# A change to a kernel

A Trainium2 kernel in raw Bass. Each change is traced through the code before it is run; then its result is given, and at the end why.

## The inputs

From the reference program:

~~~python
D_MODEL = 1024
BATCH = 1
SEQ = 256
DEPTH = 2
N_A_LAYERS = DEPTH // 2
N_B_LAYERS = DEPTH - N_A_LAYERS
LRU_WIDTH = 1280
LRU_BLOCK = 256
LRU_HEADS = LRU_WIDTH // LRU_BLOCK
CONV_WIDTH = 4
LRU_C = 8.0
N_HEADS = 8
N_KV_HEADS = 4
HEAD_DIM = 128
KV_GROUP = N_HEADS // N_KV_HEADS
MOBA_BLOCK = 256
MOBA_TOPK = 3
Q_CHUNK = 16
REL_BUCKETS = 32
REL_MAX_DIST = 128
D_FF = -(-8 * D_MODEL // (3 * 256)) * 256
RMS_EPS = 1e-6
NEG_INF = -1e30
PLE_DIM = 256
D_MIX = D_MODEL
MLA_HEADS = 8
MLA_NOPE = 64
MLA_ROPE = 32
MLA_V = 64
Q_LORA = 256
KV_LORA = 128
DIL_HEADS = 8
DIL_HEAD_DIM = 64
DIL_CONFIGS = ((128, 1), (512, 4), (2048, 16))
D_FF_2 = 2816
MACARON = 0.5
ROPE_THETA = 10000.0
EPS = 1e-6
Q_BLOCK = 128
NEG = -1e30
N_NORMS = 8
MLA_WIDTH = MLA_HEADS * MLA_V
DIL_WIDTH = DIL_HEADS * DIL_HEAD_DIM
N_IN = Q_LORA + KV_LORA + MLA_ROPE + 3 * DIL_WIDTH
_drawn_inputs = setup_inputs
def setup_inputs(seed=0):
    out = dict(first_inputs(seed))
    for name, value in second_inputs(seed + 1).items():
        if name != "x":
            out[name + "_2"] = value
    return out
def setup_inputs(seed=0):
    import zlib
    import numpy as np
    out = dict(_drawn_inputs(seed))
    spreads = {}
    factors = {'norm_mix': 8.0,
     'norm_ffn': 6.23,
     'lru_b_gates': 8.0,
     'kv_mod_b': 3.214,
     'kv_norm': 8.0,
     'rel_bias': 3.537,
     'q_norm_2': 8.0,
     'kv_norm_2': 4.403,
     'group_out_norm_2': 3.312}
    for name, (base, spread) in spreads.items():
        noise = np.random.default_rng([zlib.crc32(name.encode()), seed]).standard_normal(out[name].shape)
        drawn = base * np.exp(spread * noise) if base else spread * noise
        out[name] = __import__('jax').numpy.asarray(drawn.astype(out[name].dtype))
    for name, factor in factors.items():
        out[name] = (out[name] * factor).astype(out[name].dtype)
    return out
~~~

## The kernel

This version passes the check below. Parts that the changes do not touch are left out, as marked.

~~~python
import math
from contextlib import ExitStack
import numpy as np
import concourse.bass as bass
from concourse import mybir
F32 = mybir.dt.float32
F32R = mybir.dt.float32r
I32 = mybir.dt.int32
ALU = mybir.AluOpType
ACT = mybir.ActivationFunctionType
P = 128
S = 256
D = 1024
CH = D // P
DFF = 2816
FJ = DFF // 256
# ... lines 17 to 19 left out
HEADS = 8
KVH = 4
LAYERS2 = 2
DINNER = 2048
# ... lines 24 to 33 left out
B_LOUT = B_GATE + 3
B_FFN0 = B_LOUT + 5
B_KV = B_FFN0 + 3 * FJ
B_Q = B_KV + 4
# ... lines 38 to 43 left out
M_PLE = M_FFN + 3 * FJ
# ... lines 45 to 47 left out
RING = 3
MOD_GROUPS = 7
MOD_RING = 4
MOD_HALF = DINNER // 2
G_MIX0, G_A0, G_B0, G_KV, G_MIX1, G_A1, G_B1 = range(MOD_GROUPS)
N_MIX0, N_FFN0, N_KV, N_FFN1, N_FIN = range(5)
L_PRE1, L_POST1, L_PREMIX, L_QLAT, L_KVLAT, L_GDIL, L_GMLA, L_POSTMIX, L_PRE2, L_POST2, L_PREPLE, L_POSTPLE = range(12)
NORM_CHUNKS = [CH] * 5 + [8, 8, 8, 2, 1, 4, 4, 8, 8, 8, 8, 8] * LAYERS2
A_MIX0, A_FFN0, A_KV, A_MIX1, A_FFN1 = range(5)
LA_PRE1, LA_PREMIX, LA_QLAT, LA_KVLAT, LA_GDIL, LA_GMLA, LA_PRE2, LA_PREPLE = range(8)
APPLY_CHUNKS = [CH] * 5 + [8, 8, 2, 1, 4, 4, 8, 8] * LAYERS2
# ... lines 59 to 68 left out
    return CH if k in SUM_ALL else 6 if k in SUM_SIX else 0
# ... lines 70 to 86 left out
COL_AT = {}
# ... lines 88 to 91 left out
NCOLS = _n
def build(nc, stream, mods, x_t, cols_d, onehot, rb_t, masks, pos, p_t, out_t):
    scratch = nc.dram_tensor("bias_rows", (HEADS, P, 512), F32, kind="Internal").ap()
    with ExitStack() as ctx:
        def sb(name, shape, dt=F32):
            return ctx.enter_context(nc.sbuf_tensor(name, shape, dt))
        def sem(name):
            return ctx.enter_context(nc.semaphore(name))
        bank = [ctx.enter_context(nc.psum_tensor(f"bank{i}", [P, 512], F32)) for i in range(8)]
# ... lines 101 to 112 left out
        ones = sb("ones", [P, P])
        ident = sb("ident", [P, P])
        cols = sb("cols", [P, NCOLS])
        modc = sb("modc", [P, MOD_GROUPS * 16])
        cs = sb("cs", [P, CH])
        scale1 = sb("scale1", [P, 5 * CH])
# ... lines 119 to 125 left out
        mask = shared[:, 3072:3840].rearrange("p (k s) -> p k s", k=2)
        ptok = shared[:, 3840:4864].rearrange("p (l c s) -> p l c s", l=2, c=2)
        kr_m = shared[:, 4864:5888].rearrange("p (h s) -> p h s", h=4)
        q_dil = shared[:, 6144:8192].rearrange("p (h s) -> p h s", h=HEADS)
# ... lines 130 to 160 left out
        q_nope = area(7424, HEADS, S)
# ... lines 162 to 167 left out
        pos_i = area(4096, S).bitcast(I32)
# ... lines 169 to 184 left out
        def modcol(g, k):
            return modc[:, 16 * g + k:16 * g + k + 1]
        s_cols, s_x, s_rb, s_oh = sem("cols_landed"), sem("x_landed"), sem("rb_landed"), sem("onehot_landed")
        landed = [sem(f"slab_landed{r}") for r in range(RING)]
        mod_landed = [sem(f"mod_landed{r}") for r in range(2 * MOD_RING)]
        s_late = sem("late_landed")
# ... lines 191 to 193 left out
        hi_ready, lo_ready, slab_done = sem("hi_ready"), sem("lo_ready"), sem("slab_done")
# ... lines 195 to 206 left out
        mod_step, mod_red, modc_ready = sem("mod_step"), sem("mod_reduced"), sem("modc_ready")
        acc_zero = sem("acc_zero")
        mod_slots = [v[:, r, h * MOD_HALF:(h + 1) * MOD_HALF] for v in (mod_raw, mod_more) for r in range(2) for h in range(2)]
        def mod_slot(u):
            n = MOD_RING
            return (u % (2 * n), u // (2 * n) + 1) if u < 4 * n else (u % n, u // n - 1)
        def mod_sums(g):
            return mod_third if g == G_A1 else mod_acc[:, g % 2, :]
        scale_ready = sem("scale_ready")
# ... lines 216 to 226 left out
        tr_done, pt_done, pv_done, o_done, oh_done = sem("probs_turned"), sem("probs_t_done"), sem("pv_done"), sem("o_done"), sem("o_hi_done")
        rows_zero, swap_ready = sem("rows_zeroed"), sem("halves_exchanged")
        up_done = sem("latent_up_done")
# ... lines 230 to 235 stand in the diff
        block = ctx.enter_context(nc.Block())
        U_LRU, U_FFN0, U_MOBA, U_FFN1, U_FIN = range(5)
        def u2(l, k):
# ... lines 239 to 241 left out
        def _(sp):
            sp.dma_start(cols[:, :], cols_d).then_inc(s_cols, 16)
            sp.dma_start(x[:, :, :], x_t.rearrange("(c p) s -> p c s", p=P)).then_inc(s_x, 16)
            sp.wait_ge(mod_step, 9)
            for s in range(RING):
                sp.dma_start(raw[:, s, :], stream[s]).then_inc(landed[s], 16)
            with sp.Fori(1, SLABS // RING) as i:
                for r in range(RING):
                    src = stream[bass.ds(i * RING + r, 1)].rearrange("a p n -> p (a n)")
                    split = sp.snap(i * RING + (r - RING + 1))
                    sp.wait_ge(lo_ready, split)
                    sp.dma_start(raw[:, r, :], src).then_inc(landed[r], 16)
# ... lines 254 to 261 left out
        def _(pool):
            def mod_half(u):
                return mods[u // 2][:, u % 2 * MOD_HALF:(u % 2 + 1) * MOD_HALF]
            pool.dma_start(rb_sb[:, :], rb_t).then_inc(s_rb, 16)
            pool.dma_start(onehot_sb[0:33, :], onehot).then_inc(s_oh, 16)
            for u in range(2 * MOD_RING):
                pool.dma_start(mod_slots[u], mod_half(u)).then_inc(mod_landed[u], 16)
# ... lines 269 to 272 left out
                                    pattern=[[-1, P]], channel_multiplier=1)
            nc.gpsimd.memset(ones[:, :], 1.0).then_inc(const_ready, 1)
            for u in range(2 * MOD_RING, 5 * MOD_RING):
# ... lines 276 to 294 stand in the diff
                    if c > 2:
                        pool.wait_ge(sum_step, added)
                    pool.wait_ge(sq_ready, before(NORM_CHUNKS, n) + c + 2)
                    ins = nc.gpsimd.tensor_tensor(out=sq[:, 0:2, :], in0=sq[:, 0:2, :], in1=sq[:, c:c + 2, :], op=ALU.add)
                    if c + 2 < summed(n):
# ... lines 300 to 305 stand in the diff
                pe.matmul(out, w_h, v_h, start=start, stop=False, skip_group_check=True)
                pe.matmul(out, w_h, v_l, start=False, stop=False, skip_group_check=True)
                return pe.matmul(out, w_l, v_h, start=False, stop=stop, skip_group_check=True)
            def weights(s, lo, n):
                return w_hi[:, s % RING, lo:lo + n], w_lo[:, s % RING, lo:lo + n]
            def need_slab(s):
                pe.wait_ge(lo_ready, s + 1)
            def feature_slab(slot, out, chunk_ready=None, m_chunks=2, width=256):
                for c in range(CH):
                    if chunk_ready is not None:
                        pe.wait_ge(nl_ready, chunk_ready + c + 1)
                    for m in range(m_chunks):
# ... lines 318 to 332 stand in the diff
                    return product(bank[4 + m // 2][:, (m % 2) * S:(m % 2 + 1) * S], *weights(slot, k * D + m * P, P),
                                   v_h[:, k, :], v_l[:, k, :], start=(first and k == 0 and m % 2 == 0), stop=(last and k == 1))
                if not last:
                    for k in range(2):
                        for m in range(CH):
                            mm = one(k, m)
                    return mm
                for m in range(CH):
                    for k in range(2):
                        mm = one(k, m)
                    if m in (1, 3, 5):
                        mm.then_inc(bank_done, 1)
                return mm
            def norm_stat(n):
                at, total = norm_at(n), NORM_CHUNKS[n]
                done = before(NORM_CHUNKS, n)
                chunks = list(range(total))
                if summed(n):
                    pe.wait_ge(sum_ready, SUMMED.index(n) + 1)
                    chunks = [0, 1] + chunks[summed(n):]
                for c in chunks:
                    if not summed(n) or c > 1:
                        pe.wait_ge(sq_ready, done + c + 1)
                    mm = pe.matmul(bank[stat_bank(n)][:, 0:S], ones[:, :], sq[:, at + c, :], start=(c == 0), stop=(c == chunks[-1]))
                mm.then_inc(stat_ready, 1)
            def keep_warm(n, b=1):
                for _ in range(n):
                    pe.matmul(bank[b][:, 0:P], ones[:, :], ident[:, :], start=True, stop=True)
            def norm_between(n, first=WARM_BEFORE, then=WARM_AFTER):
                keep_warm(first)
                norm_stat(n)
                keep_warm(then)
            def slab_pair(slots, outs, chunk_ready):
                for c in range(CH):
                    pe.wait_ge(nl_ready, chunk_ready + c + 1)
                    for slot, out in zip(slots, outs):
                        for m in range(2):
                            mm = product(out[:, m * S:(m + 1) * S], *weights(slot, c * 256 + m * P, P), a_hi[:, c, :], a_lo[:, c, :],
                                         start=(c == 0 and m == 0), stop=(c == CH - 1))
                        if c == CH - 1:
                            mm.then_inc(slab_done, 1)
# ... lines 374 to 383 stand in the diff
                    for k, out in enumerate((bank[par], bank[2 + par])):
                        pe.wait_ge(lo_ready, ready + k)
                        if j is not None:
                            pe.wait_ge(hid_done, j + (f0 - 1))
                        feature_slab(slot + k, out, chunk_ready if k == 0 else None).then_inc(slab_done, 1)
                def down(j, ready, slot, par, first=False, last=False):
                    pe.wait_ge(lo_ready, ready)
                    pe.wait_ge(hl_ready, j + (f0 + 1))
                    sums_slab(slot, hid_hi[:, par], hid_lo[:, par], first, last).then_inc(slab_done, 1)
                pe.wait_ge(lo_ready, b + 2)
                slab_pair((b, b + 1), (bank[0], bank[2]), before(APPLY_CHUNKS, ap))
                if stat is not None:
                    norm_stat(stat)
                group(None, b + 3, b + 2, None, 1)
                down(0, b + 5, b + 4, 0, first=True)
                with pe.Fori(0, (FJ - 3) // 2) as k:
                    for h in range(2):
                        group(2 * k + (2 + h), 6 * k + (b + 6 + 3 * h), b + 5 + 3 * h, None, h)
                        down(2 * k + (1 + h), 6 * k + (b + 8 + 3 * h), b + 7 + 3 * h, (1 + h) % 2)
# ... lines 403 to 408 stand in the diff
                def score(k):
                    if k >= 2:
                        pe.wait_ge(sc_done, heads[k] - 1)
                    for t in range(2):
                        out = bank[k % 2][:, 0:P] if t == 0 else bank[k % 2][:, P:384]
                        parts = qk(k, t)
                        for i, (lhs, rhs) in enumerate(parts):
                            mm = pe.matmul(out, lhs, rhs, start=(t == 0 and i == 0), stop=(i == len(parts) - 1), skip_group_check=True)
                    mm.then_inc(qk_done, 1)
                def turn(k):
# ... lines 419 to 422 left out
                    for t in range(3):
                        mm = pe.transpose(bank[2 + k % 2][:, t * P:(t + 1) * P], pr[:, t * P:(t + 1) * P], ident[:, :])
                    mm.then_inc(tr_done, 1)
                def weigh(k):
                    pe.wait_ge(pt_done, heads[k] + 1)
                    lhs, out, gate = pv(k)
                    if gate is not None:
                        pe.wait_ge(o_done, gate)
                    pt = prob_t[:, heads[k] % 2]
                    pe.matmul(out[:, 0:256], lhs(0), pt[:, 0:256], start=True, stop=False, skip_group_check=True)
                    pe.matmul(out[:, 128:256], lhs(1), pt[:, 256:384], start=False, stop=True, skip_group_check=True).then_inc(pv_done, 1)
# ... lines 434 to 450 left out
            pe.wait_ge(row_ev, HEADS)
            pe.wait_ge(mod_step, 14)
# ... lines 453 to 464 left out
            keep_warm(14, 5)
            for hd in range(LHEADS):
# ... lines 467 to 470 left out
                for k in range(2):
# ... lines 472 to 474 left out
                    for c in range(2):
                        for m in range(2):
                            mm = product(bank[b][:, m * S:(m + 1) * S], *weights(s, (hd % 2) * 1024 + c * 512 + k * 256 + m * P, P),
                                         a_hi[:, 2 * hd + c, :], a_lo[:, 2 * hd + c, :], start=(c == 0 and m == 0), stop=(c == 1))
                    mm.then_inc(slab_done if k == 1 and hd in GATE_ENDS else gate_done, 1)
            pe.wait_ge(gates_ready, 2 * LHEADS)
            mod_reduce(G_A0, 2)
            pe.wait_ge(mult_ready, 1)
            keep_warm(10)
            for i in range(LHEADS):
                need_slab(B_LOUT + i)
                pe.wait_ge(zl_ready, i + 1)
# ... lines 487 to 509 stand in the diff
                      lambda k, t: [(q_a[:, k, t * P:(t + 1) * P], k_a[:, k // 2, 0:P * (t + 1)])],
                      lambda k: (lambda kt: v_a[:, kt, (k // 2) * P:(k // 2 + 1) * P], bank[4 + k % 2][:, 0:256], k - 1 if k >= 2 else None))
            for i in range(4):
                need_slab(B_O + i)
                pe.wait_ge(o_done, 2 * i + 2 if i else HEADS)
                sums_slab(B_O + i, a_hi[:, 2 * i:2 * i + 2], a_lo[:, 2 * i:2 * i + 2], i == 0, i == 3).then_inc(slab_done, 1)
                if i == 2:
                    mod_reduce(G_B1, 0)
            norm_between(N_FFN1)
            ffn(1, B_FFN1, A_FFN1)
            norm_between(N_FIN)
            for l in range(LAYERS2):
                ffn(2 + 2 * l, base2(l), apply2(l, LA_PRE1), norm2(l, L_PRE1))
# ... lines 523 to 528 left out
                for i in range(2, 8):
# ... lines 530 to 532 left out
                    if i < 6:
                        mm = feature_slab(b + i, bank[i % 4])
                    else:
                        mm = token_slab(b + i, bank[i % 4])
                    mm.then_inc(slab_done, 1)
                    if i == 3:
                        pe.wait_ge(rstd_ready, norm2(l, L_PREMIX) + 1)
                        for t in range(2):
                            mm = pe.transpose(bank[5][:, t * P:(t + 1) * P], rstd[:, norm2(l, L_PREMIX) % 2, t * P:(t + 1) * P], ident[:, :])
                        mm.then_inc(rturn_done, 1)
# ... lines 543 to 550 left out
                at = before(APPLY_CHUNKS, apply2(l, LA_KVLAT))
                pe.wait_ge(nl_ready, at + 1)
                pe.wait_ge(qkv_dve, d0 + 6)
                lat_h, lat_l = hid_hi[:, 0, 0, :], hid_lo[:, 0, 0, :]
                for k in range(2):
                    if k == 1:
                        pe.wait_ge(qkv_act, c0 + 1)
                    for m in range(2):
                        mm = product(bank[1 + k][:, m * S:(m + 1) * S], *weights(sC, 1024 + (2 * k + m) * P, P), lat_h, lat_l,
                                     start=(m == 0), stop=True)
                    mm.then_inc(up_done, 1)
                for t in range(2):
                    wh, wl = weights(sC, 1024 + 512, 512)
                    tk = slice(t * P, (t + 1) * P)
                    mm = product(bank[4 + t][:, :], lat_h[:, tk], lat_l[:, tk], wh, wl, start=True, stop=True)
                    if t == 0:
                        mm.then_inc(up_done, 1)
                mm.then_inc(slab_done, 1)
                need_slab(sQ)
                at = before(APPLY_CHUNKS, apply2(l, LA_QLAT))
                pe.wait_ge(nl_ready, at + 2)
                pe.wait_ge(qkv_act, c0 + 2)
                for k, out in enumerate((bank[3], bank[6], bank[7], bank[0])):
                    if k == 3:
                        pe.wait_ge(qkv_dve, d0 + 7)
                    for c in range(2):
                        for m in range(2):
                            mm = product(out[:, m * S:(m + 1) * S], *weights(sQ, c * 1024 + (2 * k + m) * P, P),
                                         a_hi[:, 8 + c, :], a_lo[:, 8 + c, :], start=(c == 0 and m == 0), stop=(c == 1))
                    if k < 2:
                        mm.then_inc(up_done, 1)
                mm.then_inc(slab_done, 1)
# ... lines 583 to 597 left out
                pe.wait_ge(o_done, 8 + 8 * l + 8)
# ... lines 599 to 610 left out
                for m in range(CH):
                    for k in range(2):
                        mm = product(bank[4 + m // 2][:, (m % 2) * S:(m % 2 + 1) * S], *weights(base2(l, M_PLE), k * D + m * P, P),
                                     hid_hi[:, 1, k, :], hid_lo[:, 1, k, :], start=(k == 0 and m % 2 == 0), stop=(k == 1))
                mm.then_inc(slab_done, 1)
# ... lines 616 to 626 left out
        def _(act):
            made = [0]
            def split_to(n):
                for s in range(made[0], min(n, SLABS)):
                    act.wait_ge(landed[s % RING], 16 * (s // RING + 1))
                    if s >= RING:
                        act.wait_ge(slab_done, s - RING + 1)
                    act.copy(w_hi[:, s % RING, :], raw[:, s % RING, :]).then_inc(hi_ready, 1)
                made[0] = max(made[0], min(n, SLABS))
            def squares(n, src, ready):
                for c in range(NORM_CHUNKS[n]):
                    ready(c)
                    act.activation(sq[:, norm_at(n) + c, :], src(c), ACT.Square).then_inc(sq_ready, 1)
# ... lines 640 to 647 left out
            def deferred_hi(u, gain):
                for c in range(CH):
                    act.wait_ge(x_ready, CH * u + c + 1)
                    act.activation(a_hi[:, c, :], x[:, c, :], ACT.Copy, scale=gain(c)).then_inc(nh_ready, 1)
                    if c % 2:
                        act.activation(sq[:, c - 1:c + 1, :], x[:, c - 1:c + 1, :], ACT.Square).then_inc(sq_ready, 2)
# ... lines 654 to 662 stand in the diff
                    else:
                        ins = act.activation(out(c), sq[:, c, :], ACT.Identity, bias=shift(c))
                    ins.then_inc(nh_ready, 1)
# ... lines 666 to 671 left out
            def a_out(c):
                return a_hi[:, c, :]
            def ffn(i, b):
                f0 = FJ * i
                def silu(j, par, done):
                    if i >= 2:
                        act.wait_ge(gate_scaled, (j if j is not None else par) + (FJ * (i - 2) + 1))
# ... lines 679 to 681 left out
                    if j is not None:
# ... lines 683 to 689 left out
                def high(count, land, slot):
                    act.wait_ge(landed[slot], land)
                    act.wait_ge(slab_done, count)
                    act.copy(w_hi[:, slot, :], raw[:, slot, :]).then_inc(hi_ready, 1)
# ... lines 694 to 723 left out
            act.activation(cs[:, :], cols[:, COL_AT["c"]:COL_AT["c"] + CH], ACT.Silu).then_inc(cs_ready, 1)
# ... lines 725 to 737 left out
            for i in range(5):
# ... lines 739 to 742 left out
                if i == 2:
                    act.wait_ge(row_ev, HEADS)
# ... lines 745 to 795 left out
            split_to(B_FFN0 + 2)
            x_norm(N_FFN0, U_LRU)
            normed_hi(A_FFN0, a_out, lambda c: modcol(G_A0, CH + c))
            split_to(B_FFN0 + 3)
            ffn(0, B_FFN0)
            split_to(B_KV + 2)
            x_norm(N_KV, U_FFN0)
            normed_hi(A_KV, a_out, lambda c: modcol(G_KV, c))
            split_to(B_KV + 3)
            for i in range(4):
# ... lines 806 to 813 stand in the diff
                skew = bass.AP(tensor=scratch.tensor, offset=255 - P * t, ap=[[511, P], [512 * P, HEADS], [1, n]])
                act.dma_start(bias[:, :, P * t:P * t + n], skew).then_inc(s_bias, 16)
            for i in range(4):
                act.wait_ge(slab_done, B_Q + i + 1)
                act.activation(q_a[:, 2 * i:2 * i + 2, :], bank[i][:, :].rearrange("p (c s) -> p c s", c=2), ACT.Copy,
                               scale=P ** -0.5).then_inc(qkv_act, 1)
                split_to(min(B_Q + i + 4, B_Q + 5))
            def attention(heads, copy_out=None, norm_squares=None, norm=None):
                n = len(heads)
                def exps(k):
# ... lines 824 to 827 left out
                    src, dst = sc, prob
                    for t, (lo, hi) in enumerate(((0, P), (P, 384))):
                        ins = act.activation(dst[:, h % 2, lo:hi], src[:, h % 2, lo:hi], ACT.Exp, scale=-1.0,
# ... lines 831 to 862 left out
            def post(l, k, n, phase=None, slab=None):
                warm_up()
                for b4 in range(4):
                    if k == 3:
                        act.wait_ge(f_ready, 4 * (4 * l + k) + b4 + 1)
                        src = f[:, 2 * b4:2 * b4 + 2, :]
                    else:
# ... lines 870 to 873 left out
                        src = bank[4 + b4][:, :].rearrange("p (c s) -> p c s", c=2)
                    act.activation(sq[:, 2 * b4:2 * b4 + 2, :], src, ACT.Square).then_inc(sq_ready, 2)
# ... lines 876 to 878 left out
            for l in range(LAYERS2):
# ... lines 880 to 908 left out
                act.wait_ge(rows_zero, 3)
# ... lines 910 to 935 left out
                def dilated_squares():
                    act.wait_ge(o_done, o0 + 4)
# ... lines 938 to 943 left out
                squares(norm2(l, L_GMLA), lambda c: f[:, c, :], lambda c: act.wait_ge(o_done, o0 + 5 + c))
# ... lines 945 to 953 left out
                act.wait_ge(slab_done, bf + 3 * FJ)
                act.copy(hid_hi[:, 1], ptok[:, l]).then_inc(ph_ready, 1)
# ... lines 956 to 967 left out
        def _(dve):
            made = [0]
            trig = [0]
            def split_to(n):
                for s in range(made[0], min(n, SLABS)):
                    dve.wait_ge(hi_ready, s + 1)
                    dve.tensor_tensor(w_lo[:, s % RING, :], raw[:, s % RING, :], w_hi[:, s % RING, :].bitcast(F32),
                                      ALU.subtract).then_inc(lo_ready, 1)
                made[0] = max(made[0], min(n, SLABS))
            steps = [0]
            def mod(g, kc):
                if kc == 0 and g in (G_B0, G_KV, G_MIX1, G_B1):
                    dve.wait_ge(mod_red, g - 1)
                for h in range(2):
                    u = steps[0]
                    slot, landings = mod_slot(u)
                    dve.wait_ge(mod_landed[slot], 16 * landings)
                    acc = mod_sums(g)[:, h * MOD_HALF:(h + 1) * MOD_HALF]
                    if kc == 0:
                        ins = dve.tensor_scalar(acc, mod_slots[slot], cs[:, 0:1], None, ALU.mult)
                    else:
                        dve.wait_ge(mod_step, u - 1)
                        ins = dve.scalar_tensor_tensor(out=acc, in0=mod_slots[slot], scalar=cs[:, kc:kc + 1], in1=acc,
                                                       op0=ALU.mult, op1=ALU.add)
                    ins.then_inc(mod_step, 1)
                    steps[0] += 1
# ... lines 994 to 1000 stand in the diff
                                         in1=cols[:, gain:gain + CH], op0=ALU.add, op1=ALU.mult).then_inc(scale_ready, 1)
            def root(n, features):
                dve.wait_ge(rs0_ready, n + 1)
                dve.scalar_tensor_tensor(out=nwt[:, :], in0=rs0[:, :], scalar=-0.5 / features, in1=rs0[:, :], op0=ALU.mult, op1=ALU.mult).then_inc(newton, 1)
                dve.wait_ge(newton, 2 * n + 1)
                dve.scalar_tensor_tensor(out=nwt[:, :], in0=bank[stat_bank(n)][:, 0:S], scalar=EPS * features, in1=nwt[:, :],
                                         op0=ALU.add, op1=ALU.mult).then_inc(newton, 1)
                dve.wait_ge(newton, 2 * n + 2)
                dve.scalar_tensor_tensor(out=rstd[:, n % 2, :], in0=nwt[:, :], scalar=1.5, in1=rs0[:, :], op0=ALU.add, op1=ALU.mult).then_inc(rstd_ready, 1)
# ... lines 1010 to 1012 left out
            def pair(v):
                return v.rearrange("p (c s) -> p c s", c=2)
            def deferred_low(ap, c, gain):
# ... lines 1016 to 1022 stand in the diff
                    if shift is None:
                        ins = dve.tensor_tensor(lo(c), sq[:, at + c, :], hi(c).bitcast(F32), ALU.subtract)
                    else:
                        ins = dve.scalar_tensor_tensor(out=lo(c), in0=sq[:, at + c, :], scalar=shift(c), in1=hi(c).bitcast(F32),
                                                       op0=ALU.add, op1=ALU.subtract)
                    ins.then_inc(nl_ready, 1)
# ... lines 1029 to 1037 stand in the diff
                return a_hi[:, c, :]
            def a_l(c):
                return a_lo[:, c, :]
            def bank_sums(phase, b4, slab):
# ... lines 1042 to 1045 left out
            def add_gated(phase, slab, gate):
                for c in range(CH):
                    if c % 2 == 0:
                        bank_sums(phase, c // 2, slab)
                    dve.scalar_tensor_tensor(out=x[:, c, :], in0=bank[4 + c // 2][:, (c % 2) * S:(c % 2 + 1) * S], scalar=gate(c),
                                             in1=x[:, c, :], op0=ALU.mult, op1=ALU.add).then_inc(x_ready, 1)
# ... lines 1052 to 1055 left out
            def rope_angle(part):
                kind, k = part // 2, part % 2
                if part == 0:
                    dve.wait_ge(s_late, 48)
                    link(dve.tensor_copy(pos_f, pos_i))
# ... lines 1061 to 1073 left out
            def ffn(i, b):
                def early(kc):
                    if i == 0:
                        mod(G_A1, kc)
# ... lines 1078 to 1089 left out
                def hidden(j, par, up, first=False):
                    if i >= 2:
# ... lines 1092 to 1095 left out
                        dve.wait_ge(up_scaled, j + (FJ * (i - 2) + 1))
# ... lines 1097 to 1106 left out
                def low(count, slot):
                    dve.wait_ge(hi_ready, count)
                    dve.tensor_tensor(w_lo[:, slot, :], raw[:, slot, :], w_hi[:, slot, :].bitcast(F32), ALU.subtract).then_inc(lo_ready, 1)
# ... lines 1110 to 1114 left out
                early(0)
# ... lines 1116 to 1119 left out
                early(1)
                hidden(1, 1, b + 4, True)
                split_to(b + 7)
                angle(2)
                early(2)
                hidden_lo(1, 1)
# ... lines 1126 to 1136 stand in the diff
                    for h in range(2):
                        g = b + 5 + 3 * h
                        gate(2 * k + (2 + h), h, 6 * k + (g + 1))
                        low(6 * k + (g + 4), g % RING)
                        hidden(2 * k + (2 + h), h, 6 * k + (g + 2))
                        low(6 * k + (g + 5), (g + 1) % RING)
                        hidden_lo(2 * k + (2 + h), h)
                        low(6 * k + (g + 6), (g + 2) % RING)
                        if i == 0:
                            for m, gr in enumerate((G_KV, G_MIX1)):
                                for v in range(2):
                                    u = s0 + 4 * h + 2 * m + v
                                    slot, landings = mod_slot(u)
                                    dve.wait_ge(mod_landed[slot], 32 * k + 16 * landings)
                                    dve.wait_ge(mod_step, 8 * k + (u - 3))
                                    acc = mod_sums(gr)[:, v * MOD_HALF:(v + 1) * MOD_HALF]
                                    dve.scalar_tensor_tensor(out=acc, in0=mod_slots[slot], scalar=cs[:, bass.ds(2 * k + h, 1)],
                                                             in1=acc, op0=ALU.mult, op1=ALU.add).then_inc(mod_step, 1)
                if i == 0:
                    steps[0] += 32
                made[0] = b + 3 * (FJ - 2) + 5
                j = FJ - 1
                gate(j, j % 2, b + 3 * j)
# ... lines 1160 to 1170 stand in the diff
            dve.memset(rbb[32:33, :, :], 1.0).then_inc(rbb_ready, 1)
            dve.memset(xp[:, :, :, 0:3], 0.0).then_inc(pad_zero, 1)
            dve.wait_ge(lam_act, 2)
# ... lines 1174 to 1179 left out
            lam_link(dve.tensor_scalar(v, u, 2.0, None, ALU.add))
# ... lines 1181 to 1184 left out
            for d in range(ATANH_LAST - 2, 1, -2):
                lam_link(dve.scalar_tensor_tensor(out=v, in0=v, scalar=1.0 / d, in1=s2, op0=ALU.add, op1=ALU.mult))
            lam_link(dve.scalar_tensor_tensor(out=v, in0=v, scalar=1.0, in1=s1, op0=ALU.add, op1=ALU.mult))
            at = COL_AT["lambda"]
            lam_link(dve.tensor_scalar(lam[:, 5, :], cols[:, at:at + LCH], -1.0, 0.0, ALU.mult, ALU.max))
            lam_link(dve.scalar_tensor_tensor(out=v, in0=v, scalar=2.0, in1=lam[:, 5, :], op0=ALU.mult, op1=ALU.add))
            lam_link(dve.tensor_scalar(lam[:, 7, :], v, 8.0, None, ALU.mult))
            assert lam_n[0] == LAM_STEPS
            for l in range(LAYERS2):
                for k in range(2):
                    at = COL_AT["gains2"] + 64 * l + CH * (1 + 4 * k)
                    dve.tensor_scalar(half_g[:, 16 * l + CH * k:16 * l + CH * k + CH], cols[:, at:at + CH], 0.5, None, ALU.mult).then_inc(half_ready, 1)
# ... lines 1197 to 1204 left out
            dve.wait_ge(scale_ready, 1)
# ... lines 1206 to 1242 left out
            for hd in range(LHEADS):
# ... lines 1244 to 1247 left out
                dve.scalar_tensor_tensor(out=r_g[:, h2, :], in0=tmp, scalar=1.0, in1=r_g[:, h2, :], op0=ALU.add, op1=ALU.mult).then_inc(mult2_ready, 1)
# ... lines 1249 to 1252 left out
            for hd in range(LHEADS):
# ... lines 1254 to 1266 left out
                if hd in (2, 3):
                    mod(G_B0, hd)
# ... lines 1269 to 1271 left out
            mod(G_B0, 4)
            split_to(B_LOUT + 5)
            mod(G_B0, 5)
            mod(G_B0, 6)
            split_to(B_LOUT + 6)
            mod(G_B0, 7)
            split_to(B_LOUT + 7)
            mod_columns(G_A0, 2)
            split_to(B_FFN0 + 2)
            dve.wait_ge(modc_ready, G_A0 + 1)
            add_gated(0, B_LOUT + 4, lambda c: modcol(G_A0, c))
            mod_columns(G_B0, 3)
            scale_of(1, G_B0, 0, COL_AT["norm_ffn"])
            root(N_FFN0, D)
            dve.wait_ge(scale_ready, 2)
            normed(A_FFN0, N_FFN0, x_src, lambda c: scale1[:, CH + c:CH + c + 1], a_h, a_l, lambda c: modcol(G_A0, CH + c))
# ... lines 1288 to 1315 stand in the diff
                def scores(k):
                    h = heads[k]
                    dve.wait_ge(qk_done, h + 1)
# ... lines 1319 to 1321 left out
                    for t, (lo, hi) in enumerate(((0, P), (P, 384))):
                        ins = dve.tensor_tensor_reduce(dst[:, h % 2, lo:hi], bank[k % 2][:, lo:hi], add(k)[:, lo:hi], -1.0, 3.0e38,
                                                       ALU.add, ALU.min, nmax[:, h % 2, t:t + 1])
                    ins.then_inc(sc_done, 1)
                def normalise(k):
# ... lines 1327 to 1331 left out
                    for t, (lo, hi) in enumerate(((0, P), (P, 384))):
                        ins = dve.tensor_scalar(pr[:, h % 2, lo:hi], pr[:, h % 2, lo:hi], rsum[:, h % 2, t:t + 1], None, ALU.mult)
# ... lines 1334 to 1343 left out
            def moba_out(h):
# ... lines 1345 to 1347 left out
                dve.tensor_tensor(a_lo[:, h, :], bank[4 + h % 2][:, 0:256], a_hi[:, h, :].bitcast(F32), ALU.subtract).then_inc(o_done, 1)
# ... lines 1349 to 1358 left out
            dve.wait_ge(scale_ready, 5)
# ... lines 1360 to 1380 left out
            def post(l, k, n, gain=None, then=None):
# ... lines 1382 to 1394 left out
                def add(q):
                    c2 = slice(2 * q, 2 * q + 2)
                    dve.wait_ge(f_scaled, p5 + q + 2)
                    dve.tensor_tensor(x[:, c2, :], x[:, c2, :], f[:, c2, :], ALU.add).then_inc(x_ready, 2)
                def first():
# ... lines 1400 to 1407 left out
                    for c in range(2):
                        dve.wait_ge(f_scaled, p5 + c + 1)
                        dve.tensor_tensor(x[:, c, :], x[:, c, :], f[:, c, :], ALU.add).then_inc(x_ready, 1)
                def low(q):
                    if then is not None:
                        for c in (2 * q, 2 * q + 1):
                            deferred_low(then[0], c, then[1])
# ... lines 1415 to 1433 left out
            def rope_dilated(dst, g, sums, scale, taken, swaps):
# ... lines 1435 to 1440 left out
                if dst is k_dil:
                    dve.tensor_tensor(dst[:, 2 * g:2 * g + 2, :], rt[:, 0:2, :], rt[:, 2:4, :], ALU.add).then_inc(qkv_dve, 1)
# ... lines 1443 to 1447 left out
            for l in range(LAYERS2):
# ... lines 1449 to 1468 left out
                dve.wait_ge(rows_zero, 3)
# ... lines 1470 to 1507 left out
                dve.tensor_tensor(q_rope[:, :, :], rt[:, 0:2, :], rt[:, 2:4, :], ALU.add).then_inc(qkv_dve, 1)
                split_to(b + 13)
                def pair_out(k):
                    if k % 2:
                        h = HEADS + 16 * l + k
                        dve.wait_ge(pv_done, h + 1)
                        dve.tensor_copy(f[:, (k // 2 + 4) % 8, :], bank[4 + (k // 2) % 2][:, 0:256]).then_inc(o_done, 1)
# ... lines 1515 to 1529 left out
                dve.tensor_tensor(hid_lo[:, 1], ptok[:, l], hid_hi[:, 1].bitcast(F32), ALU.subtract).then_inc(pl_ready, 1)
# ... lines 1531 to 1533 left out
                split_to(bf + 3 * FJ + 5)
# ... lines 1535 to 1551 left out
                post(l, 3, norm2(l, L_POSTPLE), gain2(l, 7), then)
def rope_slot(h):
    return h % 4
GATE_ENDS = (1, 3, 4)
# ... lines 1556 to 1563 stand in the diff
NORM_STEP = 9
OUT_ORDER = (2, 3, 0, 1)
def conv_count(i, k, m):
    return 5 * i + 2 * k + m + 1
def wide(w):
    return w.reshape(-1, P, w.shape[1]).transpose(1, 0, 2).reshape(P, -1)
def stream_slabs(a):
    win = a["lru_w_in"][0]
    for at in (LRU, 0):
        for i in range(5):
            yield wide(win[:, at + 256 * i:at + 256 * (i + 1)])
# ... lines 1575 to 1647 left out
def shape_constants():
# ... lines 1649 to 1659 left out
    masks = np.stack([np.concatenate([m[:P, :P], m[P:, :]], axis=1) for m in (causal, dilated)]).astype(np.float32)
    return onehot, masks
def kernel(**inputs):
# ... lines 1663 to 1665 left out
    onehot, masks = shape_constants()
# ... lines 1667 to 1672 left out
    mods = np.empty((8 * MOD_GROUPS, P, DINNER), np.float32)
    for n, slab in enumerate(mod_slabs(a)):
        mods[n] = slab
# ... lines 1676 to 1692 left out
~~~

## The check

Each version is built for the chip and then run in the instruction-level simulator with its race detector on. The run must end, and the outputs must be finite and agree with the reference within bounds. A version can fail by a data race, a semaphore race, a deadlock, NaN or inf, wrong values, a read of memory that it has not written, or a refusal by the build. The simulator fills memory that was never written with NaN and refuses most reads of bytes that still belong to an earlier tile.

## Change 1, to the kernel above

~~~diff
--- before.py
+++ after.py
@@ -230,6 +230,7 @@
         trig_step, trig_act, rope_ready = sem("trig_step"), sem("trig_act"), sem("rope_ready")
         ph_ready, pl_ready = sem("p_hi_ready"), sem("p_lo_ready")
         pg_scaled, pg_ready = sem("ple_gate_scaled"), sem("ple_gate_ready")
+        kv_used = sem("kv_input_used")
         gate_scaled, up_scaled = sem("gate_scaled"), sem("up_scaled")
         table_ready, rturn_done, rcol_ready = sem("rope_over_rms_ready"), sem("rms_turned"), sem("rms_column_ready")
         eps_ready, warmed = sem("eps_ready"), sem("table_warmed")
@@ -276,19 +277,26 @@
                 slot, _ = mod_slot(u)
                 pool.wait_ge(mod_step, u - 2 * MOD_RING + 1)
                 pool.dma_start(mod_slots[slot], mod_half(u)).then_inc(mod_landed[slot], 16)
-            with pool.Fori(5, 16 * MOD_GROUPS // MOD_RING) as i:
-                for r in range(MOD_RING):
-                    src = mods[bass.ds(i * 2 + r // 2, 1)].rearrange("a p n -> p (a n)")[:, r % 2 * MOD_HALF:(r % 2 + 1) * MOD_HALF]
-                    used = pool.snap(i * MOD_RING + (r - MOD_RING + 1))
-                    pool.wait_ge(mod_step, used)
-                    pool.dma_start(mod_slots[r], src).then_inc(mod_landed[r], 16)
-            pool.wait_ge(mod_red, MOD_GROUPS)
-            pool.dma_start(mask, masks.rearrange("k p s -> p k s")).then_inc(s_late, 16)
-            pool.dma_start(ptok, p_t.rearrange("l (c p) s -> p l c s", p=P)).then_inc(s_late, 16)
-            pool.wait_ge(o_done, HEADS)
-            pool.dma_start(pos_i, pos).then_inc(s_late, 16)
-            for zeroed in (kr_m, q_dil, q_nope):
-                nc.gpsimd.memset(zeroed, 0.0).then_inc(rows_zero, 1)
+            def mod_loads(lo, hi):
+                with pool.Fori(lo // MOD_RING, hi // MOD_RING) as i:
+                    for r in range(MOD_RING):
+                        src = mods[bass.ds(i * 2 + r // 2, 1)].rearrange("a p n -> p (a n)")[:, r % 2 * MOD_HALF:(r % 2 + 1) * MOD_HALF]
+                        used = pool.snap(i * MOD_RING + (r - MOD_RING + 1))
+                        pool.wait_ge(mod_step, used)
+                        pool.dma_start(mod_slots[r], src).then_inc(mod_landed[r], 16)
+            mod_loads(5 * MOD_RING, 16 * G_KV + MOD_RING)
+            for g in (G_KV, G_MIX1):
+                pool.wait_ge(mod_red, g - 1)
+                nc.gpsimd.memset(mod_sums(g), 0.0).then_inc(acc_zero, 1)
+            mod_loads(16 * G_KV + MOD_RING, 16 * MOD_GROUPS)
+            def fill_for_block_two():
+                pool.wait_ge(mod_red, MOD_GROUPS)
+                pool.dma_start(mask, masks.rearrange("k p s -> p k s")).then_inc(s_late, 16)
+                pool.dma_start(ptok, p_t.rearrange("l (c p) s -> p l c s", p=P)).then_inc(s_late, 16)
+                pool.wait_ge(o_done, HEADS)
+                pool.dma_start(pos_i, pos).then_inc(s_late, 16)
+                for zeroed in (kr_m, q_dil, q_nope):
+                    nc.gpsimd.memset(zeroed, 0.0).then_inc(rows_zero, 1)
             added = 0
             for i, n in enumerate(SUMMED):
                 for c in range(2, summed(n), 2):
@@ -300,6 +308,8 @@
                         ins.then_inc(sum_step, 1)
                         added += 1
                 ins.then_inc(sum_ready, 1)
+                if n == N_FFN1:
+                    fill_for_block_two()
         @block.tensor
         def _(pe):
             def product(out, w_h, w_l, v_h, v_l, start, stop):
@@ -318,15 +328,17 @@
                         mm = product(out[:, m * S:(m + 1) * S], *weights(slot, c * width + m * P, P), a_hi[:, c, :], a_lo[:, c, :],
                                      start=(c == 0 and m == 0), stop=(c == CH - 1))
                 return mm
-            def token_slab(slot, out, chunks=CH):
-                for c in range(chunks):
+            def token_slab(slot, out, used=None):
+                for c in range(CH):
                     for t in range(2):
                         wh, wl = weights(slot, c * 256, 256)
                         o = out[:, t * 256:(t + 1) * 256]
                         lh, ll = a_hi[:, c, t * P:(t + 1) * P], a_lo[:, c, t * P:(t + 1) * P]
                         pe.matmul(o, lh, wh, start=(c == 0 and t == 0), stop=False, skip_group_check=True)
                         pe.matmul(o, ll, wh, start=False, stop=False, skip_group_check=True)
-                        mm = pe.matmul(o, lh, wl, start=False, stop=(c == chunks - 1), skip_group_check=True)
+                        mm = pe.matmul(o, lh, wl, start=False, stop=(c == CH - 1), skip_group_check=True)
+                    if used is not None and c < CH - 1:
+                        mm.then_inc(used, 1)
                 return mm
             def sums_slab(slot, v_h, v_l, first, last):
                 def one(k, m):
@@ -374,10 +386,10 @@
             def mod_reduce(g, b):
                 pe.wait_ge(mod_step, MOD_LAST[g])
                 for m in range(16):
-                    mm = pe.matmul(bank[b][:, m:m + 1], mod_sums(g)[:, m * P:(m + 1) * P], ones[:, 0:1],
+                    mm = pe.matmul(bank[b][:, m * 32:(m + 1) * 32], mod_sums(g)[:, m * P:(m + 1) * P], ones[:, 0:32],
                                    start=True, stop=True)
                 mm.then_inc(mod_red, 1)
-            def ffn(i, b, ap, stat=None):
+            def ffn(i, b, ap, stat=None, tail=None):
                 f0 = FJ * i
                 def group(j, ready, slot, chunk_ready=None, j_par=None):
                     par = j_par
@@ -403,6 +415,8 @@
                 j = FJ - 1
                 group(j, b + 3 * j, b + 3 * j - 1, None, j % 2)
                 down(j - 1, b + 3 * j + 2, b + 3 * j + 1, (j - 1) % 2)
+                if tail is not None:
+                    tail()
                 down(j, b + 3 * j + 3, b + 3 * j + 2, j % 2, last=True)
             def attention(heads, qk, pv, between=None):
                 n = len(heads)
@@ -487,23 +501,23 @@
                 sums_slab(B_LOUT + i, a_hi[:, 2 * i:2 * i + 2], a_lo[:, 2 * i:2 * i + 2], i == 0, i == LHEADS - 1).then_inc(slab_done, 1)
             mod_reduce(G_B0, 3)
             norm_between(N_FFN0)
-            ffn(0, B_FFN0, A_FFN0)
-            mod_reduce(G_KV, 2)
-            keep_warm(8)
+            ffn(0, B_FFN0, A_FFN0, None, lambda: mod_reduce(G_KV, 1))
+            keep_warm(WARM_BEFORE)
             norm_stat(N_KV)
             mod_reduce(G_MIX1, 3)
-            keep_warm(4)
             need_slab(B_KV + 1)
             slab_pair((B_KV, B_KV + 1), (bank[0], bank[1]), before(APPLY_CHUNKS, A_KV))
             for i in range(2, 4):
                 need_slab(B_KV + i)
-                pe.wait_ge(modc_ready, i + 2)
-                token_slab(B_KV + i, bank[i]).then_inc(slab_done, 1)
-            mod_reduce(G_A1, 4)
+                if i == 3:
+                    pe.wait_ge(modc_ready, G_MIX1 + 1)
+                token_slab(B_KV + i, bank[i], kv_used if i == 3 else None).then_inc(slab_done, 1)
             for i in range(4):
                 need_slab(B_Q + i)
                 pe.wait_ge(qkv_act, i + 1)
                 feature_slab(B_Q + i, bank[i], before(APPLY_CHUNKS, A_MIX1) if i == 0 else None).then_inc(slab_done, 1)
+                if i == 0:
+                    mod_reduce(G_A1, 4)
             pe.wait_ge(qkv_act, 8)
             pe.wait_ge(modc_ready, G_A1 + 1)
             attention(list(range(HEADS)),
@@ -654,9 +668,9 @@
             def gain2(l, k):
                 return lambda c: col("gains2", 64 * l + CH * k + c)
             def normed_hi(ap, out, shift=None, free=None, at=0):
-                if free is not None:
-                    act.wait_ge(slab_done, free)
                 for c in range(APPLY_CHUNKS[ap]):
+                    if free is not None:
+                        act.wait_ge(*free(c))
                     act.wait_ge(nt_ready, before(TURNED_CHUNKS, ap) + c + 1)
                     if shift is None:
                         ins = act.copy(out(c), sq[:, at + c, :])
@@ -806,8 +820,8 @@
                 act.wait_ge(slab_done, B_KV + i + 1)
                 dst = k_a[:, 2 * i:2 * i + 2, :] if i < 2 else v_a[:, :, 256 * (i - 2):256 * (i - 1)]
                 act.copy(dst, bank[i][:, :].rearrange("p (c s) -> p c s", c=2)).then_inc(qkv_act, 1)
-                if i == 3:
-                    normed_hi(A_MIX1, a_out, lambda c: modcol(G_MIX1, c), B_Q)
+                if i == 2:
+                    normed_hi(A_MIX1, a_out, lambda c: modcol(G_MIX1, c), lambda c: (kv_used, c + 1) if c < CH - 1 else (slab_done, B_Q))
                 split_to(B_KV + i + 4)
             act.wait_ge(mod_red, G_A1 + 1)
             for t, n in ((0, P), (1, 256)):
@@ -994,7 +1008,7 @@
             def mod_columns(g, b):
                 dve.wait_ge(mod_red, g + 1)
                 at = COL_AT["mod_b"] + 16 * g
-                dve.tensor_tensor(modc[:, 16 * g:16 * g + 16], bank[b][:, 0:16], cols[:, at:at + 16], ALU.add).then_inc(modc_ready, 1)
+                dve.tensor_tensor(modc[:, 16 * g:16 * g + 16], bank[b][:, 0:512:32], cols[:, at:at + 16], ALU.add).then_inc(modc_ready, 1)
             def scale_of(k, g, at, gain):
                 dve.wait_ge(modc_ready, g + 1)
                 dve.scalar_tensor_tensor(out=scale1[:, CH * k:CH * k + CH], in0=modc[:, 16 * g + at:16 * g + at + CH], scalar=1.0,
@@ -1016,7 +1030,7 @@
                 dve.wait_ge(nh_ready, before(APPLY_CHUNKS, ap) + c + 1)
                 dve.scalar_tensor_tensor(out=a_lo[:, c, :], in0=x[:, c, :], scalar=gain(c), in1=a_hi[:, c, :].bitcast(F32),
                                          op0=ALU.mult, op1=ALU.subtract).then_inc(nl_ready, 1)
-            def normed(ap, n, src, gain, hi, lo, shift=None, at=0):
+            def normed(ap, n, src, gain, hi, lo, shift=None, at=0, ahead=1):
                 a0, m = before(APPLY_CHUNKS, ap), APPLY_CHUNKS[ap]
                 def low(c):
                     dve.wait_ge(nh_ready, a0 + c + 1)
@@ -1029,9 +1043,10 @@
                 for c in range(m):
                     dve.scalar_tensor_tensor(out=sq[:, at + c, :], in0=src(c), scalar=gain(c), in1=rstd[:, n % 2, :],
                                              op0=ALU.mult, op1=ALU.mult).then_inc(nt_ready, 1)
-                    if c >= 1:
-                        low(c - 1)
-                low(m - 1)
+                    if c >= ahead:
+                        low(c - ahead)
+                for c in range(max(m - ahead, 0), m):
+                    low(c)
             def x_src(c):
                 return x[:, c, :]
             def a_h(c):
@@ -1126,11 +1141,7 @@
                 split_to(b + 8)
                 angle(3)
                 early(3)
-                early(4)
                 if i == 0:
-                    for g in (G_KV, G_MIX1):
-                        dve.wait_ge(mod_red, g - 1)
-                        dve.memset(mod_sums(g), 0.0).then_inc(acc_zero, 1)
                     dve.wait_ge(acc_zero, 2)
                 s0 = steps[0]
                 with dve.Fori(0, (FJ - 3) // 2) as k:
@@ -1160,11 +1171,11 @@
                 split_to(b + 3 * j + 3)
                 hidden(j, j % 2, b + 3 * j + 1)
                 if i == 0:
-                    mod(G_A1, 5)
+                    mod(G_A1, 4)
                 split_to(b + 3 * j + 4)
                 hidden_lo(j, j % 2)
                 if i == 0:
-                    mod(G_A1, 6)
+                    mod(G_A1, 5)
                 split_to(b + 3 * j + 5)
             dve.wait_ge(s_rb, 16)
             dve.tensor_copy(rbb[0:32, :, :], rb_sb[:, :].unsqueeze(2).to_broadcast([32, HEADS, P])).then_inc(rbb_ready, 1)
@@ -1288,28 +1299,29 @@
             split_to(B_FFN0 + 3)
             ffn(0, B_FFN0)
             split_to(B_KV + 2)
-            mod_columns(G_KV, 2)
+            add_gated(1, B_FFN0 + 3 * FJ - 1, lambda c: modcol(G_B0, CH + c))
+            mod_columns(G_KV, 1)
             scale_of(2, G_KV, CH, COL_AT["kv_norm"])
-            add_gated(1, B_FFN0 + 3 * FJ - 1, lambda c: modcol(G_B0, CH + c))
             root(N_KV, D)
             dve.wait_ge(scale_ready, 3)
             normed(A_KV, N_KV, x_src, lambda c: scale1[:, 2 * CH + c:2 * CH + c + 1], a_h, a_l, lambda c: modcol(G_KV, c))
             split_to(B_KV + 3)
             mod_columns(G_MIX1, 3)
             scale_of(3, G_MIX1, CH, COL_AT["norm_mix"] + CH)
+            mod(G_A1, 6)
+            split_to(B_KV + 4)
             mod(G_A1, 7)
-            split_to(B_KV + 4)
+            split_to(B_KV + 5)
+            dve.wait_ge(scale_ready, 4)
+            normed(A_MIX1, N_KV, x_src, lambda c: scale1[:, 3 * CH + c:3 * CH + c + 1], a_h, a_l, lambda c: modcol(G_MIX1, c), ahead=CH)
+            split_to(B_KV + 6)
             mod(G_B1, 0)
-            split_to(B_KV + 5)
-            mod(G_B1, 1)
-            split_to(B_KV + 6)
-            dve.wait_ge(scale_ready, 4)
-            normed(A_MIX1, N_KV, x_src, lambda c: scale1[:, 3 * CH + c:3 * CH + c + 1], a_h, a_l, lambda c: modcol(G_MIX1, c))
             split_to(B_KV + 7)
-            mod(G_B1, 2)
             mod_columns(G_A1, 4)
             for i in range(3):
-                mod(G_B1, 3 + i)
+                mod(G_B1, 2 * i + 1)
+                if i < 2:
+                    mod(G_B1, 2 * i + 2)
                 split_to(min(B_Q + i + 4, B_Q + 5))
             def attention(heads, add, copy_out, norm=None):
                 n = len(heads)
@@ -1556,8 +1568,8 @@
 ATANH_LAST = 17
 LAM_STEPS = 5 + (ATANH_LAST - 3) // 2 + 4
 TRIG_AT = [9, 16, 24, 31]
-MOD_ORDER = ([(g, k) for g in (G_MIX0, G_A0, G_B0) for k in range(8)] + [(G_A1, k) for k in range(5)]
-             + [(g, k) for k in range(8) for g in (G_KV, G_MIX1)] + [(G_A1, k) for k in range(5, 8)] + [(G_B1, k) for k in range(8)])
+MOD_ORDER = ([(g, k) for g in (G_MIX0, G_A0, G_B0) for k in range(8)] + [(G_A1, k) for k in range(4)]
+             + [(g, k) for k in range(8) for g in (G_KV, G_MIX1)] + [(G_A1, k) for k in range(4, 8)] + [(G_B1, k) for k in range(8)])
 MOD_LAST = [2 * max(i for i, (h, _) in enumerate(MOD_ORDER) if h == g) + 2 for g in range(MOD_GROUPS)]
 UP2 = 6
 WARM_BEFORE, WARM_AFTER = 10, 24
~~~

### Trace

1. The diff in order.
 - New semaphore `kv_used`.
 - Pool: the mod loads are split into `mod_loads(20, 52)` and `mod_loads(52, 112)`, with two memsets of `mod_sums(G_KV)` and `mod_sums(G_MIX1)` between them. The late fill (mask, ptok, pos_i, three memsets) becomes a function called after the `N_FFN1` sums.
 - PE: `token_slab` can increment `used` per chunk. `mod_reduce` writes 16 x 32 columns, a whole bank. `ffn` gets a `tail`. G_KV is reduced into bank 1 inside `ffn(0)`, and `keep_warm(8)` becomes `keep_warm(WARM_BEFORE)`. The wait on `modc_ready` before the `i == 2` token slab goes, and the A1 reduction moves.
 - ACT: `normed_hi` takes a wait per chunk, and A_MIX1 starts at `i == 2`.
 - DVE: `mod_columns` reads `0:512:32`. `normed` gets `ahead`. The memsets and `early(4)` go, and the mod calls and `add_gated` are reordered.
 - `MOD_ORDER` follows.

2. Mod order. MIX0, A0 and B0 take 24 pairs, so u = 0..47. A1 kc 0..3 takes u = 48..55, giving s0 = 56. The Fori has (11-3)//2 = 4 trips of 8 steps, u = 56..87. First trip: u = 56 is slot 0, landings 13, and waits `mod_step` >= 53, the count after u = 52. A middle trip, k = 2, h = 0: u = 72 waits 32*2 + 16*13 = 272 = 16*17, and `mod_slot(72)` gives landings 17. The last trip ends at u = 87. Then A1 4 and 5 (in the FFN tail), 6 and 7 follow as u = 88..95, and B1 0..5 come in order. The order agrees with `MOD_ORDER`.

3. Pool loads. `Fori(5, 13)` covers u = 20..51 and `Fori(13, 28)` covers 52..111. Load u waits `mod_step` >= u-3, which frees the slot used by u-4. Can the memset wait starve the DVE? Pool waits `mod_red` >= 2, then 3, with u = 51 already issued. PE's `mod_reduce(G_B0, 3)` needs 48 steps, all loaded. DVE needs u = 52 only inside `ffn(0)`, after `mod_columns(G_B0, 3)`. There is no cycle.

4. The memsets. `mod_sums(G_KV)` is half 1, last read by the G_A0 reduction (`mod_red` 2). `mod_sums(G_MIX1)` is half 0, last read by G_B0's (`mod_red` 3). DVE waits `acc_zero` >= 2, which Pool's two completions now give. GpSimd memset into SBUF is legal. Closed by those waits.

5. The late fill runs only if `N_FFN1` is in `SUMMED`; the lists are in left-out lines. If it is, `rope_angle(0)` waits `s_late` 48 behind sums that need only squares preceding that FFN. The printed lines do not decide membership, so no failure is claimed.

6. `mod_reduce` width. 16 * 32 = 512 fp32 columns, one 2 KiB bank. Every matmul has `start=True, stop=True` on its own columns, so clearing bits harms nothing. Column 32m holds sum m, and the slice `0:512:32` has 16 elements, matching `cols[:, at:at + 16]`. The DVE reads one PSUM operand and one SBUF operand, which is legal.

7. G_KV into bank 1, the writing side. In the tail, j = 10 and par = 0, so the last group uses banks 0 and 2. Group 9 used banks 1 and 3. Is bank 1 free? `down(9)` waits `hl_ready` >= 10, which follows `hidden(9)` and its gate, so the readers of bank 1 should be finished. `MOD_LAST[G_KV]` is 2*42+2 = 86, reached in the DVE loop. The write itself is safe.

8. G_KV in bank 1, the reading side. DVE after `ffn(0)` runs `split_to(B_KV + 2)`, then `add_gated(1, B_FFN0 + 3 * FJ - 1, ...)`, then `mod_columns(G_KV, 1)`, which reads `bank[1][:, 0:512:32]`. What does PE write to bank 1 meanwhile? After the tail come `down(j, ..., last=True)` and then `keep_warm(WARM_BEFORE)` with `WARM_BEFORE` = 10. Its definition is `def keep_warm(n, b=1)`, with body `pe.matmul(bank[b][:, 0:P], ones[:, :], ident[:, :], start=True, stop=True)`. So ten matmuls write columns 0..127 of bank 1 with ones @ ident, that is 1.0 everywhere.

9. Is anything between them? Could PE be held until DVE has read? `keep_warm` has no wait. The preceding `down` waits only `lo_ready` and `hl_ready`, which DVE increments before `add_gated`. Could DVE's read be ordered after the warm matmuls instead? `mod_columns` waits `mod_red` >= 4, incremented by the tail before them. `add_gated` depends on the last down slab, also before them. The next signal from PE after the warm matmuls is `stat_ready`, used by `root(N_KV, D)`, which DVE reaches after `mod_columns`. Neither direction is ordered. The same bank and all quadrants are involved, so it is both a data race and a possible bank collision; the Trainium skill's PSUM page says that two engines must be semaphore-guarded by bank and quadrant.

10. The values suffer too. The warm matmuls follow the last down directly while DVE is doing eight gated adds, so columns 0, 32, 64 and 96 likely hold 1.0 when read, and modc 0..3 of G_KV (shift of chunks 0..3) would be wrong. Before the change, G_KV sat in bank 2, away from warm bank 1.

11. `kv_used`. `token_slab` for i = 3 increments after chunks 0..6, and ACT waits `c + 1`, then `slab_done` B_Q for chunk 7. So `a_hi[c]` is rewritten after its last matmul, and DVE writes `a_lo[c]` after `nh_ready`. DVE's `ahead=CH` writes all of `sq` first; A_KV's `low` calls had already waited for ACT's reads of `sq`. DVE's `split_to(B_KV + 5)` needs ACT's split at i = 1, before A_MIX1. Bank 3 is guarded by `modc_ready` 5. No fault.

12. A1 into bank 4 now follows B_Q slab 0, whose `nl_ready` wait comes after `add_gated` has read bank 4. DVE's A1 steps 6 and 7 precede A_MIX1, so no cycle arises.

13. Weighing. The unordered pair on bank 1, PE's warm matmuls against DVE's `mod_columns(G_KV, 1)`, exists on every schedule and is met in the first block, before any output could be compared. Wrong values are its consequence and rank behind it. The unseen membership of `SUMMED` is a lesser doubt. The forecast is a report of a data race on bank 1.

Verdict before the run: it fails with a data race (chance of passing: 4 in 100).

### Result

The version failed with a data race.

~~~text
PsumBankConflict: PSUM bank conflict (core 0): DVE READ(bank1) and the earlier PE WRITE(bank1) both use PSUM bank 1, partitions 0-31, and nothing orders them: the earlier instruction is PE instruction #2588 and engine DVE is only synchronized with PE instructions through #2578.
Prior Instruction I-2236 :  PE Matmult out=[dt.float32@bank1_set:[[512, 128], [1, 128]]] in=[dt.float32@ident_set:[[128, 128], [1, 128]], dt.float32@ones_set:[[128, 128], [1, 128]]] start_tensor_calc=True stop_tensor_calc=True tile_size=(128, 128) tile_position=(0, 0) 
Current Instruction I-12288 : DVE TensorTensor wait:S[mod_reduced]>=4 out=[dt.float32@modc_set+48:[[112, 128], [1, 16]]] in=[dt.float32@bank1_set:[[512, 128], [32, 16]], dt.float32@cols_set+334:[[402, 128], [1, 16]]] op=AluOpType.add  update:S[modc_ready]++1
~~~

## Trying a fix

Steps 8 and 9 found this. DVE's `mod_columns(G_KV, 1)` is ordered only through PE #2578; #2588 is ten instructions later, matching `WARM_BEFORE` = 10 default-bank warm matmuls. The warming needs a bank without a pending reader: bank 3, whose hidden-9 reads finished before `down(9)`.

~~~diff
--- before.py
+++ after.py
@@ -503,5 +503,5 @@
             norm_between(N_FFN0)
             ffn(0, B_FFN0, A_FFN0, None, lambda: mod_reduce(G_KV, 1))
-            keep_warm(WARM_BEFORE)
+            keep_warm(WARM_BEFORE, 3)
             norm_stat(N_KV)
             mod_reduce(G_MIX1, 3)
~~~

Bank 1 then keeps the G_KV sums until `slab_pair`, which waits for `nl_ready`, after DVE's read. Bank 3 was last used by group 9, and `mod_reduce(G_MIX1, 3)` later overwrites all its columns in PE order. No count changes and no wait is added. The risk is a second fault hidden behind this one: the late fill depends on `SUMMED`, and the new per-chunk `kv_used` ordering has not yet run. Passing is likely. Chance of passing: 85 in 100.

The patched version passed the check.

The run confirms that nothing else stops this version in the simulator; it was not run on a chip. The patch cures the fault: the ten warm matmuls keep their number and place, and only their bank changes, so no wait is added and no part of the change is given up. That the reads of bank 3 end before `down(9)` rests partly on the left-out body of `hidden`. That `norm_stat(N_KV)` does not write bank 1 before the read rests on the left-out body of `stat_bank`; the run reports no such conflict.

## Why change 1 failed

The PSUM page of the Trainium skill gives the rule: two engines that touch one bank and quadrant must be ordered, whichever columns they use. In the kernel before the change the G_KV sums sat in bank 2 while warm-up used bank 1, and DVE read them before `add_gated`.

The values on a chip could be wrong: the warm matmuls may put 1.0 in columns 0, 32, 64 and 96 before the read, or overlap the read as a bank collision, which the skill page says raises an error and mostly returns wrong data to a reader.

The trace in hindsight. The forecast of a data race on bank 1 was right, and steps 8 and 9 decided it. One detail of step 9 is inexact: the printed `root` waits for `rs0_ready`, not for `stat_ready`; as `root(N_KV, D)` comes after the read either way, the conclusion stands. Step 10's wrong values are a consequence that the run did not show, since it stopped at the conflict. Step 7 leaned on the left-out readers of bank 1, and step 5 left `SUMMED` open. The patched version keeps both parts and passes, so in the simulator bank 1 is free for the tail reduction, and the late fill does run, as the waits for `rows_zero` 3 need it. It also keeps the `kv_used` waits of step 11 and the Pool memsets of step 4 without a report.

To carry over. When a change moves a result into another PSUM bank or keeps it there longer, list every later write to that bank up to the read, including dummy warm-up matmuls whose bank is a default argument. Check that those sharing a quadrant with the read are ordered against it, and after it where they overwrite columns that it reads, and do not stop at the semaphore of the matmul that produced the result.
